# A change to a kernel

A Trainium2 kernel in raw Bass. Each change is traced through the code before it is run; then its result is given, and at the end why.

## The inputs

From the reference program:

~~~python
D_MODEL = 1024
BATCH = 1
SEQ = 512
DEPTH = 1
LRU_WIDTH = 512
LRU_BLOCKS = 8
LRU_BD = LRU_WIDTH // LRU_BLOCKS
LRU_C = 8.0
CONV_W = 4
DIFF_HEADS = 4
DIFF_HD = 64
DIFF_QBLK = 128
SWA_HEADS = 8
SWA_KV_HEADS = 2
SWA_GROUP = SWA_HEADS // SWA_KV_HEADS
SWA_HD = 64
WINDOW = 128
SWA_BLK = WINDOW
N_BRANCHES = 3
BRANCH_WIDTH = 512
REL_BUCKETS = 32
REL_MAX_DIST = 128
N_ATTN_HEADS = DIFF_HEADS + SWA_HEADS
N_EXPERTS = 32
TOP_K = 4
D_FF = 1024
SWIGLU_LIMIT = 7.0
SWIGLU_ALPHA = 1.702
MOE_BLK = 128
NORM_EPS = 1e-6
NEG_INF = -1e30
IN_SPLITS = (LRU_WIDTH, LRU_WIDTH,
             DIFF_HEADS * 2 * DIFF_HD, DIFF_HEADS * 2 * DIFF_HD, DIFF_HEADS * 2 * DIFF_HD,
             SWA_HEADS * SWA_HD, SWA_KV_HEADS * SWA_HD, SWA_KV_HEADS * SWA_HD,
             N_BRANCHES * D_MODEL)
IN_WIDTH = sum(IN_SPLITS)
DN_HEADS = 8
DN_HEAD_DIM = 64
DN_WIDTH = DN_HEADS * DN_HEAD_DIM
DN_CONV = 3
DN_CHUNK = 64
ATT_GROUPS = ((128, 1), (512, 4), (2048, 16))
N_GROUPS = 3
def setup_inputs(seed=0):
    out = dict(first_inputs(seed))
    for name, value in second_inputs(seed + 1).items():
        if name != "x":
            out[name + "_2"] = value
    return out
def setup_inputs(seed=0):
    import zlib
    import numpy as np
    out = dict(_drawn_inputs(seed))
    spreads = {}
    factors = {'norm_mix': 5.698,
     'norm_ffn': 2.866,
     'conv_b': 3.281,
     'lru_ba': 8.0,
     'lru_bx': 8.0,
     'diff_qnorm': 8.0,
     'diff_knorm': 8.0,
     'diff_lambda': 4.247,
     'diff_subln': 38.121,
     'swa_qnorm': 8.0,
     'swa_knorm': 8.0,
     'swa_sinks': 200.0,
     'b_router': 14.574,
     'b1': 8.0,
     'b2': 42.304,
     'dn_out_norm_w_2': 21.092,
     'attn_q_norm_w_2': 23.759,
     'attn_k_norm_w_2': 22.407,
     'norm2_w_2': 6.488}
    for name, (base, spread) in spreads.items():
        noise = np.random.default_rng([zlib.crc32(name.encode()), seed]).standard_normal(out[name].shape)
        drawn = base * np.exp(spread * noise) if base else spread * noise
        out[name] = jnp.asarray(drawn.astype(out[name].dtype))
    for name, factor in factors.items():
        out[name] = (out[name] * factor).astype(out[name].dtype)
    return out
~~~

## The kernel

This version passes the check below. Parts that the changes do not touch are left out, as marked.

~~~python
from contextlib import ExitStack, contextmanager
import math
import numpy as np
import concourse.bass as bass
from concourse import mybir
F32 = mybir.dt.float32
U32 = mybir.dt.uint32
I32 = mybir.dt.int32
F32R = mybir.dt.float32r
BF16 = mybir.dt.bfloat16
ACT = mybir.ActivationFunctionType
ALU = mybir.AluOpType
AX = mybir.AxisListType
P = 128
T = 512
TT = T // P
D = 1024
DK = D // P
# ... lines 19 to 97 left out
def pack_columns(i):
    def col(a):
        return np.asarray(a).reshape(-1, P).T
# ... lines 101 to 120 left out
    for name, (_, n) in COLS.items():
# ... lines 122 to 140 left out
class WeightRing:
    def __init__(self, nc, ctx):
        self.nc = nc
        self.buf, self.part = twin(nc, ctx, "weight_ring", [P, 12, UNIT_F])
        self.loaded = [ctx.enter_context(nc.semaphore(f"weights_loaded{s}")) for s in range(8)]
        self.used = ctx.enter_context(nc.semaphore("weights_used"))
        self.rounded = ctx.enter_context(nc.semaphore("weights_rounded"))
        self.split = ctx.enter_context(nc.semaphore("weights_split"))
# ... lines 149 to 151 left out
        self.done = {"act": 0, "dve": 0}
# ... lines 153 to 155 left out
    def restart(self, at):
        self.base = self.issued = self.taken = self.done["act"] = self.done["dve"] = at
# ... lines 158 to 168 left out
    def view(self, where, slot, dims):
        return where[:, slot, 0:dims[0] * dims[1]].rearrange("p (a b) -> p a b", a=dims[0])
    def slot(self, t):
        return (t - self.base) % self.slots
    def hi_slot(self, t):
        return self.slots + (t - self.base) % (self.slots // 2)
    def landed(self, t):
        return 16 * sum(len(self.units[u][0]) if isinstance(self.units[u][0], list) else 1
                        for u in range(self.base, t + 1) if self.slot(u) == self.slot(t))
    def load(self, sp, n):
        for _ in range(n):
# ... lines 180 to 183 left out
            s = self.slot(t)
            if t - self.base >= self.slots:
                sp.wait_ge(self.used, t - self.base - self.slots + 1)
            view = self.view(self.buf, s, dims)
            if isinstance(source, list):
                w = dims[1] // len(source)
                for g, part in enumerate(source):
                    sp.dma_start(view[:, :, w * g:w * g + w], part).then_inc(self.loaded[s], 16)
            else:
                sp.dma_start(view, source).then_inc(self.loaded[s], 16)
            self.issued += 1
    def landed_before(self, sp):
        sp.nop().then_inc(self.loaded[self.slot(self.issued)], 16)
        self.issued += 1
    def settle(self, sp):
        for t in range(max(self.base, self.issued - self.slots), self.issued):
            sp.wait_ge(self.loaded[self.slot(t)], self.landed(t))
    def ahead(self, who, eng, upto):
        end = len(self.units) if self.limit is None else self.limit
        while self.done[who] <= upto and self.done[who] < end:
            t = self.done[who]
            n = self.size(t)
            full, lo = self.buf[:, self.slot(t), 0:n], self.part[:, self.slot(t), 0:n]
            hi = self.part[:, self.hi_slot(t), 0:n]
            if who == "act":
                eng.wait_ge(self.loaded[self.slot(t)], self.landed(t))
                if t - self.base >= self.slots // 2:
                    eng.wait_ge(self.used, t - self.base - self.slots // 2 + 1)
                self.nc.scalar.activation(hi, full, ACT.Copy).then_inc(self.rounded, 1)
            else:
                eng.wait_ge(self.rounded, t - self.base + 1)
                self.nc.vector.tensor_tensor(lo, full, hi, ALU.subtract).then_inc(self.split, 1)
            self.done[who] += 1
    def take(self, pe):
        t = self.taken
        self.taken += 1
        pe.wait_ge(self.split, t - self.base + 1)
        dims = self.units[t][1]
        return self.view(self.part, self.hi_slot(t), dims), self.view(self.part, self.slot(t), dims)
def cols_of(w, k, c0, n=P):
    return w[0][:, k, c0:c0 + n], w[1][:, k, c0:c0 + n]
def build(nc, a, out):
    ctx = ExitStack()
    with ctx:
        dma_ok = ctx.enter_context(nc.allow_non_contiguous_dma(reason="weight tiles are strided"))
        ring = WeightRing(nc, ctx)
        def sb(stack, name, shape, dt=F32):
            return stack.enter_context(nc.sbuf_tensor(name, shape, dt))
        x_tok, x_part = twin(nc, ctx, "x_tok", [P, TT, D])
        xn_tok, xn_part = twin(nc, ctx, "xn_tok", [P, TT, D])
# ... lines 234 to 236 left out
        small = sb(ctx, "small", [P, 64])
        ps = ctx.enter_context(nc.psum_tensor("ps", [P, 8, 512], F32))
        K = {}
# ... lines 240 to 243 left out
        ident, head_sum, ones = K["ident"], K["head_sum"], K["ones"]
        def col(name, j=0, n=1):
            base, _ = COLS[name]
            return cols[:, base + j:base + j + n]
        @contextmanager
        def stage(*names):
            with ExitStack() as s:
                sems = [s.enter_context(nc.semaphore(n)) for n in names]
                with nc.Block() as block:
                    yield [block] + sems
                nums = [x.num for x in sems]
                nc.all_engine_barrier(sems_to_clear=range(min(nums), max(nums) + 1))
# ... lines 256 to 260 left out
        ring.slots = 4
# ... lines 262 to 269 left out
        ring.add_pair(wide(w_in, 2560), DK, 512, by_rows=False)
# ... lines 271 to 311 left out
        mod_cols = sb(first_block, "mod_cols", [P, 48])
        gate_rows = sb(first_block, "gate_rows", [P, 2, D])
        def reset_ring():
            nums = [s.num for s in ring.loaded + [ring.used, ring.rounded, ring.split]]
            nc.all_engine_barrier(sems_to_clear=range(min(nums), max(nums) + 1))
        mixer = ctx.enter_context(ExitStack())
        hT_hi = sb(mixer, "hT_hi", [P, DK, T], F32R)
        a_scale, gains, minus_lam = small[:, 16:20], small[:, 32:34], small[:, 34:35]
        cond = sb(mixer, "cond", [P, DK])
# ... lines 321 to 345 stand in the diff
                act.wait_ge(small_loaded, 16)
                act.wait_ge(lam_abs, 1)
                nc.scalar.activation(small[:, 20:24], small[:, 20:24], ACT.Exp, scale=-1.0).then_inc(lam_exp, 1)
                act.wait_ge(lam_sums, 1)
                nc.scalar.activation(small[:, 36:38], small[:, 36:38], ACT.Exp).then_inc(lam_exps, 1)
                act.wait_ge(lam_exp, 1)
                nc.scalar.activation(small[:, 20:24], small[:, 20:24], ACT.Ln, bias=col("one")).then_inc(lam_ln, 1)
                for t in range(TT):
                    act.wait_ge(x_loaded[t], 16)
                    nc.scalar.activation(hT_hi[:, 2 * t:2 * t + 2, :].rearrange("p k n -> p (k n)"), x_tok[:, t, :], ACT.Square,
# ... lines 356 to 370 stand in the diff
                for c in range(1, DK):
                    dve.wait_ge(tile_loaded[c], 16)
                    dve.drain()
                    if c < DK - 1:
# ... lines 375 to 383 stand in the diff
                                                       ALU.mult, ALU.max).then_inc(lam_abs, 1)
                        nc.vector.tensor_scalar(key_gain[:, :], col("attn_qnorm"), HD ** -0.5, col("attn_knorm"), ALU.mult, ALU.mult)
                        nc.vector.tensor_scalar(gains[:, 0:1], col("diff_qnorm"), HD ** -0.5, col("diff_knorm"), ALU.mult, ALU.mult)
                        nc.vector.tensor_scalar(gains[:, 1:2], col("swa_qnorm"), HD ** -0.5, col("swa_knorm"), ALU.mult, ALU.mult)
                        lv = [col("diff_lambda", HD * j, HD) for j in range(4)]
                        nc.vector.tensor_tensor(lam_prod[:, 0, :], lv[0], lv[1], ALU.mult)
                        nc.vector.tensor_tensor(lam_prod[:, 1, :], lv[2], lv[3], ALU.mult)
                        dve.drain()
                        nc.vector.tensor_reduce(small[:, 36:38], lam_prod, AX.X, ALU.add).then_inc(lam_sums, 1)
                    if c == 5:
                        dve.wait_ge(lam_exps, 1)
                        nc.vector.tensor_tensor(minus_lam, small[:, 37:38], small[:, 36:37], ALU.subtract)
                        dve.drain()
                        nc.vector.tensor_scalar(minus_lam, minus_lam, -LAMBDA_INIT, None, ALU.add)
                        dve.wait_ge(lam_ln, 1)
                        nc.vector.tensor_scalar(small[:, 24:28], col("lru_lambda", 0, BC), -1.0, 0.0, ALU.mult, ALU.max)
                        dve.drain()
# ... lines 401 to 415 stand in the diff
            bank = lambda k: ps[:, banks[k % len(banks)], :]
            def root(act, halves):
                if halves:
                    act.wait_ge(summed, 1)
                nc.scalar.activation(small[:, 12:16], small[:, 8:12], ACT.Sqrt, scale=1.0 / D, bias=col("eps")).then_inc(rooted, 1)
            def factors(dve, halves):
                if halves:
                    nc.vector.tensor_tensor(small[:, 8:12], small[:, 0:4], small[:, 4:8], ALU.add).then_inc(summed, 1)
                dve.wait_ge(rooted, 1)
                nc.vector.reciprocal(small[:, 8:12], small[:, 12:16])
                dve.drain()
            def rows(dve):
                for t in range(TT):
                    nc.vector.tensor_scalar(xn_tok[:, t, :], x_tok[:, t, :], small[:, 8 + t:9 + t], None, ALU.mult).then_inc(rows_ready, 1)
            def turn(pe, k):
                if k == 0:
                    pe.wait_ge(rows_ready, TT)
                if k >= len(banks):
                    pe.wait_ge(lo_ready, k - len(banks) + 1)
                for t in range(TT):
                    last = nc.tensor.transpose(bank(k)[:, P * t:P * t + P], xn_tok[:, t, P * k:P * k + P], ident)
                last.then_inc(turned, 1)
            def to_hi(act, k):
                if shift is None:
                    act.wait_ge(turned, k + 1)
                    nc.scalar.activation(hi[:, k, :], bank(k), ACT.Identity, scale=scale(k), bias=0.0).then_inc(hi_ready, 1)
# ... lines 442 to 444 left out
                else:
                    act.wait_ge(turned, k + 1)
                    nc.scalar.activation(full[:, k, :], bank(k), ACT.Identity, scale=scale(k), bias=shift(k)).then_inc(full_ready, 1)
                    act.wait_ge(full_ready, k // 2 + 1)
                    nc.scalar.activation(hi[:, k, :], full[:, k, :], ACT.Copy).then_inc(hi_ready, 1)
            def to_lo(dve, k):
                if shift is None:
                    dve.wait_ge(hi_ready, k + 1)
                    nc.vector.scalar_tensor_tensor(lo[:, k, :], bank(k), scale(k), hi[:, k, :], ALU.mult, ALU.subtract).then_inc(lo_ready, 1)
                    return
                if k % 2:
                    dve.wait_ge(turned, k + 1)
                    nc.vector.tensor_scalar(full[:, k, :], bank(k), scale(k), shift(k), ALU.mult, ALU.add).then_inc(odd_ready, 1)
                dve.wait_ge(hi_ready, k + 1)
                nc.vector.tensor_tensor(lo[:, k, :], full[:, k, :], hi[:, k, :], ALU.subtract).then_inc(lo_ready, 1)
            return root, factors, rows, turn, to_hi, to_lo
        in_ring = lambda x: x[:, 6:8, :].rearrange("p s n -> p (s n)").rearrange("p (k t) -> p k t", k=DK)
        hT_full, hT_lo = in_ring(ring.buf), in_ring(ring.part)
# ... lines 463 to 465 left out
        x_flat = x_tok[:, :, :].rearrange("p t d -> p (t d)")
        xn_flat = xn_tok[:, :, :].rearrange("p t d -> p (t d)")
        def chan(buf, at_, n=BC, w=T):
            return buf[:, at_:at_ + n * w].rearrange("p (c t) -> p c t", c=n)
# ... lines 470 to 477 left out
        bias_rows = nc.dram_tensor("bias_rows", (N_BIAS_HEADS, TOEP), F32)
        bias_room = ring.buf[:, 8:12, :].rearrange("p s n -> p (s n)")
        shift_d = bias_room[:, 0:2048].rearrange("p (h x) -> p h x", h=4)
        shift_s = bias_room[:, 2048:4096].rearrange("p (h x) -> p h x", h=8)
        onehot, mask = bias_room[0:BUCKETS, 4096:4096 + TOEP], bias_room[0:N_BIAS_HEADS, 4736:4736 + TOEP]
        rel_bias, rows = bias_room[0:BUCKETS, 5376:5376 + N_BIAS_HEADS], bias_room[0:N_BIAS_HEADS, 5504:5504 + TOEP]
        half = TOEP // 2
# ... lines 485 to 501 stand in the diff
                ring.load(sp, 2)
                sp.wait_ge(bias_summed, 1)
                sp.dma_start(bias_rows.ap(), rows).then_inc(bias_stored, 16)
                sp.wait_ge(bias_stored, 16)
                src = bass.AP(tensor=bias_rows.ap().tensor, offset=0, ap=[[1, P], [TOEP, 4], [1, 512]])
                sp.dma_start(shift_d, src).then_inc(shifted, 16)
                src = bass.AP(tensor=bias_rows.ap().tensor, offset=4 * TOEP + 256, ap=[[1, P], [TOEP, 8], [1, 256]])
                sp.dma_start(shift_s, src).then_inc(shifted, 16)
                ring.load(sp, 4)
                sp.wait_ge(lru_loaded, 32)
            @block.tensor
            def _(pe):
                w = None
                def prod(n):
                    nonlocal w
                    if n % 2 == 0:
                        w = ring.take(pe)
                    if n >= 4:
                        pe.wait_ge(raw_ready, n - 3)
# ... lines 521 to 523 left out
                    last.then_inc(group_ready, 1)
                    if n == 7:
                        pe.wait_ge(group_ready, n + 1)
                        nc.tensor.nop().then_inc(ring.used, 1)
                def gates(c):
                    if c == 0:
                        pe.wait_ge(lru_loaded, 32)
                    pe.wait_ge(conv_ready, c + 1)
                    if c >= 2:
                        pe.wait_ge(gates_done, 2 * c - 2)
                    at = 4 + 2 * (c % 2)
                    nc.tensor.matmul(ps[:, at, :], lru_w[:, 0, c, :], xc[:, c, :], start=True, stop=True)
                    nc.tensor.matmul(ps[:, at + 1, :], lru_w[:, 1, c, :], xc[:, c, :], start=True, stop=True).then_inc(gates_ready, 1)
                def bias_sums():
                    pe.wait_ge(bias_loaded, 48)
# ... lines 539 to 541 left out
                    last.then_inc(bias_ready, 1)
                def flip(j):
                    if j == 0:
                        pe.wait_ge(shifted, 32)
                    if j < 4:
                        pe.wait_ge(gates_done, 6 if j < 2 else 8)
                    else:
                        pe.wait_ge(flip_copied, j - 3)
                    src = shift_d[:, j, :] if j < 4 else shift_s[:, 2 * j - 8:2 * j - 6, :]
# ... lines 551 to 567 stand in the diff
                pe.wait_ge(bias_summed, 1)
                for c in range(BC):
                    gates(c)
                    prod(3 + c)
                prod(7)
                for j in range(8):
                    flip(j)
            @block.scalar
            def _(act):
                def flip_out(j):
                    act.wait_ge(flipped, j + 1)
                    if j < 4:
                        nc.scalar.activation(diff_bias[:, j, :], ps[:, 4 + j, :], ACT.Copy).then_inc(flip_copied, 1)
                    else:
                        nc.scalar.activation(swa_bias[:, 2 * j - 8:2 * j - 6, :], ps[:, j, :].rearrange("p (h x) -> p h x", h=2), ACT.Copy)
                def raw(c):
                    ring.ahead("act", act, first_unit + c // 2 + 1)
                    act.wait_ge(group_ready, c + 1)
# ... lines 586 to 593 stand in the diff
                ring.ahead("act", act, first_unit + 3)
                for c in range(BC):
                    if c == 3:
                        ring.ahead("act", act, first_unit + 4)
                    at = 4 + 2 * (c % 2)
                    act.wait_ge(gates_ready, c + 1)
                    nc.scalar.activation(r_gate[:, c, :], ps[:, at, :], ACT.Sigmoid, bias=col("lru_ba", c)).then_inc(gates_done, 1)
                    nc.scalar.activation(i_gate[:, c, :], ps[:, at + 1, :], ACT.Sigmoid, bias=col("lru_bx", c)).then_inc(gates_done, 1)
                act.wait_ge(gates_done, 2 * BC)
                for c in range(BC):
                    nc.scalar.activation(a_dec[:, c, :], r_gate[:, c, :], ACT.Exp, scale=a_scale[:, c:c + 1]).then_inc(decay_ready, 1)
                for c in range(BC):
                    nc.scalar.activation(mult_[:, c, :], r_gate[:, c, :], ACT.Tanh, scale=a_scale[:, c:c + 1]).then_inc(tanh_ready, 1)
                for c in range(BC):
                    act.wait_ge(square_ready, c + 1)
                    nc.scalar.activation(mult_[:, c, :], mult_[:, c, :], ACT.Sqrt, scale=-1.0).then_inc(mult_ready, 1)
                for c in range(BC):
                    act.wait_ge(group_ready, 5 + c)
                    nc.scalar.activation(gelu[:, c, :], ps[:, c, :], ACT.Gelu_apprx_tanh).then_inc(gelu_ready, 1)
                for j in range(8):
# ... lines 614 to 622 stand in the diff
                for c in range(BC):
                    if c == 1:
                        dve.wait_ge(bias_ready, 1)
                        for j in range(2):
                            nc.vector.tensor_tensor(rows[:, half * j:half * j + half], ps[0:N_BIAS_HEADS, 4 + j, 0:half],
                                                    mask[:, half * j:half * j + half], ALU.add)
                        dve.drain().then_inc(bias_summed, 1)
                    ring.ahead("dve", dve, first_unit + c // 2 + 1)
                    taps = [col("conv_w", 4 * c + k) for k in range(4)]
                    dve.wait_ge(raw_ready, c + 1)
                    nc.vector.tensor_scalar(xc[:, c, :], xp[:, c, 0:T], taps[0], col("conv_b", c), ALU.mult, ALU.add)
# ... lines 634 to 637 left out
                    last.then_inc(conv_ready, 1)
                ring.ahead("dve", dve, first_unit + 3)
                for c in range(BC):
                    if c == 3:
                        ring.ahead("dve", dve, first_unit + 4)
                    dve.wait_ge(gates_done, 2 * c + 2)
                    nc.vector.tensor_tensor(xc[:, c, :], xc[:, c, :], i_gate[:, c, :], ALU.mult)
                dve.drain()
                for c in range(BC):
                    dve.wait_ge(decay_ready, c + 1)
                    nc.vector.tensor_tensor(i_gate[:, c, :], a_dec[:, c, :], a_dec[:, c, :], ALU.mult)
                dve.drain()
                for c in range(BC):
                    dve.wait_ge(tanh_ready, c + 1)
                    nc.vector.scalar_tensor_tensor(mult_[:, c, :], i_gate[:, c, :], 1.0, mult_[:, c, :], ALU.add, ALU.mult)\
                        .then_inc(square_ready, 1)
                for c in range(BC):
                    dve.wait_ge(mult_ready, c + 1)
# ... lines 656 to 659 left out
                for c in range(BC):
                    dve.wait_ge(gelu_ready, c + 1)
                    nc.vector.tensor_tensor(oT[:, 0, c, :], oT[:, 0, c, :], gelu[:, c, :], ALU.mult)
        def attention(units, stats, s_buf, p_turned):
# ... lines 664 to 670 left out
            with stage("scores_ready", "scores_read", "maxima_ready", "exps_ready", "probs_ready", "turned", "turned_read",
# ... lines 672 to 706 left out
                def _(act):
                    for i in range(N + 2):
# ... lines 709 to 714 left out
                        if i < N:
# ... lines 716 to 721 left out
                            for j in range(n):
                                s = s_buf[:, i % 3, pitch * j:pitch * j + w]
                                last = nc.scalar.activation(s, s, ACT.Exp, bias=stats[:, 0, at_[i] + j:at_[i] + j + 1],
# ... lines 725 to 727 left out
                def _(dve):
# ... lines 729 to 737 left out
                    for i in range(N + 3):
                        if i < N:
# ... lines 740 to 746 left out
                            nc.vector.tensor_tensor(s, seg_view(s_bank[i % 2], u), u["bias"], ALU.add).then_inc(scores_read, 1)
# ... lines 748 to 759 left out
                        if 1 <= i <= N:
# ... lines 761 to 771 left out
                            nc.vector.reciprocal(recip, sums)
# ... lines 773 to 784 left out
        def lay_out(elements, batches, units, subs=(), after=(), room_after=None, out_after=None, gate_after=None, lse=False, mods=0):
# ... lines 786 to 796 left out
            for u in range(n_units + 1):
                job(("round", u), "act", 2.0, 3, ("round", u - 1) if u else None, ("prod", last_in[u - 2] + 1, 0) if u >= 2 else None)
                job(("split", u), "dve", 2.4, 3, ("round", u), ("split", u - 1) if u else None)
# ... lines 800 to 929 left out
        def stream(hT, elements, batches, units, order, sq, factors, v_turn, stats, s_buf, p_turned, sub=None, merge=None, side=None, lse_of=None, mods=None):
            N = len(units)
            first_unit = ring.taken
# ... lines 933 to 952 left out
            with stage("group_ready", "bank_free0", "bank_free1", "squared", "summed", "rooted", "factors_ready", "spread_ready",
# ... lines 954 to 995 left out
                if mods is not None:
                    @block.gpsimd
                    def _(pool):
                        for g, at in enumerate(mods["from"]):
                            if g:
                                pool.wait_ge(mod_added, DK * g)
                            if mods["after"][g]:
                                pool.wait_ge(mod_summed, mods["after"][g])
                            nc.gpsimd.memset(mods["sum"][g], 0.0)
                            pool.drain()
                            pool.dma_start(mods["sum"][g][0:1, :], a["b_ada"][0:1, at:at + 512]).then_inc(mod_started, 16)
                            for c in range(DK):
                                n = DK * g + c
                                if c and (mod_rooms[n] == mod_rooms[n - 1]):
                                    pool.wait_ge(mod_added, n)
                                elif c >= 2:
                                    pool.wait_ge(mod_added, n - 1)
                                pool.dma_start(mod_room(n), w_ada[P * c:P * c + P, at:at + 512]).then_inc(mod_loaded[mod_rooms[n]], 16)
                @block.tensor
                def _(pe):
# ... lines 1016 to 1021 left out
                    def prod(e, k):
# ... lines 1023 to 1033 left out
                        if k == steps - 1:
                            last.then_inc(group_ready, 1)
                            if e == len(elements) - 1:
                                pe.wait_ge(group_ready, e + 1)
# ... lines 1038 to 1122 left out
                    def mod_total(g):
# ... lines 1124 to 1130 left out
                        last.then_inc(mod_summed, 1)
# ... lines 1132 to 1157 left out
                def _(act):
# ... lines 1159 to 1163 left out
                    def square(e):
                        b, _ = batch_of[e]
                        act.wait_ge(group_ready, e + 1)
# ... lines 1167 to 1171 left out
                    def out(e):
                        x = elements[e]
                        bank = bank_of(e)
                        act.wait_ge(group_ready, e + 1)
# ... lines 1176 to 1179 left out
                        elif x["kind"] == "k":
                            nc.scalar.activation(room_of(e, x["dst"]), bank, ACT.Identity, scale=x["gain"], bias=0.0).then_inc(bank_free[e % 2], 1)
# ... lines 1182 to 1185 left out
                        elif x["kind"] == "branch":
# ... lines 1187 to 1191 left out
                            nc.scalar.activation(merge["branch"][:, branch_at[e] % 4, :], bank, ACT.Copy, scale=0.5).then_inc(bank_free[e % 2], 1)
                        else:
# ... lines 1194 to 1200 left out
                            nc.scalar.activation(gate_room(e), bank, ACT.Tanh, scale=0.5).then_inc(bank_free[e % 2], 1)
# ... lines 1202 to 1207 left out
                    def square_root(b):
# ... lines 1209 to 1212 left out
                        nc.scalar.activation(root(b)[:, 0:m], ps[:, 2, 0:m], ACT.Sqrt, scale=1.0 / HD, bias=col("eps")).then_inc(rooted, 1)
# ... lines 1214 to 1218 left out
                    def sub_square_root(h):
# ... lines 1220 to 1222 left out
                        nc.scalar.activation(sub["root"][:, 0:TT], ps[:, 2, 0:TT], ACT.Sqrt, scale=1.0 / P, bias=col("eps")).then_inc(rooted, 1)
# ... lines 1224 to 1274 left out
                    def mod_read(g):
                        act.wait_ge(mod_summed, g + 1)
# ... lines 1277 to 1314 left out
                def _(dve):
                    sinks_seen = [0]
                    def sums(b):
                        m = 8 * len(batches[b]["elements"])
                        dve.wait_ge(rooted, sums_before["sum", b] + 1)
# ... lines 1320 to 1335 left out
                    def sub_sums(h):
                        dve.wait_ge(rooted, sums_before["sub_sums", h] + 1)
# ... lines 1338 to 1592 left out
        def merge_branches(hT, sources, mergedT, sig, gated):
            NB = len(sources)
            first_unit = ring.taken
# ... lines 1596 to 1598 left out
                def _(sp):
                    ring.load(sp, 6 * NB)
# ... lines 1601 to 1626 left out
                def _(act):
                    def round_source(n):
                        full, hi, _ = sources[n]
                        nc.scalar.activation(hi, full, ACT.Copy).then_inc(source_rounded, 1)
                    round_source(0)
                    for p in range(2 * NB):
                        ring.ahead("act", act, first_unit + 3 * p + 1)
                        if p % 2 == 0 and p // 2 + 1 < NB:
                            round_source(p // 2 + 1)
                        for m in range(4):
                            i = 4 * p + m
                            ring.ahead("act", act, first_unit + 3 * p + 2 + m // 2)
                            act.wait_ge(gate_ready, i + 1)
                            if i >= 2:
                                act.wait_ge(merged, i - 1)
                            nc.scalar.activation(sig[:, i % 2, :], ps[:, m, :], ACT.Sigmoid).then_inc(sig_ready, 1)
# ... lines 1643 to 1663 left out
        def project_out(srcT, gate, load_x=None, more=()):
            full, hi, lo = srcT
            first_unit = ring.taken
# ... lines 1667 to 1669 left out
                def _(sp):
                    if load_x is not None:
                        sp.dma_start(x_tok[:, :, :], load_x.rearrange("(t p) d -> p t d", p=P)).then_inc(x_loaded, 16)
                    for dst, src in more:
                        sp.dma_start(dst, src).then_inc(more_loaded, 16)
                    ring.load(sp, 4)
                    if more:
                        sp.wait_ge(more_loaded, 16 * len(more))
# ... lines 1678 to 1696 left out
                def _(act):
                    for k in range(DK):
                        nc.scalar.activation(hi[:, k, :], full[:, k, :], ACT.Copy).then_inc(rounded, 1)
                    for j in range(2):
                        ring.ahead("act", act, first_unit + 2 * j + 2)
                        for t in range(TT):
                            act.wait_ge(x_ready, 4 * j + t + 1)
                            nc.scalar.activation(ring.buf[:, 11 - 4 * j, 512 * t:512 * t + 512], x_tok[:, t, 512 * j:512 * j + 512], ACT.Square,
                                                 accum_out=small[:, 4 * j + t:4 * j + t + 1])
# ... lines 1706 to 1778 left out
        def route(norm_sems, tables_loaded, first_rounded, hf_even, hf_odd, h_turned, h_ready, h_stored, turned_logits, logits_copied,
# ... lines 1780 to 1786 left out
            def on_sync(sp, load_ahead):
                sp.dma_start(w_router[:, :, :], a["w_router"][0].rearrange("(k p) e -> p k e", p=P)).then_inc(tables_loaded, 16)
                sp.dma_start(b2_sb[:, :], a["b2"][0]).then_inc(tables_loaded, 16)
                load_ahead(sp)
                for t in range(TT):
                    sp.wait_ge(h_ready, t + 1)
                    sp.dma_start(h_rows[P * t:P * t + P, :], h_out[:, t, :]).then_inc(h_stored, 16)
                ring.settle(sp)
                sp.wait_ge(h_stored, 16 * TT)
# ... lines 1796 to 1798 left out
            def on_tensor(pe):
# ... lines 1800 to 1830 left out
                nc.tensor.matmul(ps[:, 1, 0:E * TT + E], K["before"], chosen[:, :, :].rearrange("p t e -> p (t e)"), start=True, stop=False)
# ... lines 1832 to 1844 left out
            def on_scalar(act, clear_bias):
# ... lines 1846 to 1852 left out
                for k in range(0, DK, 2):
                    act.wait_ge(norm_turned, k + 1)
                    nc.scalar.activation(hfT[:, k, :], ps[:, k % 4, :], ACT.Identity, scale=mod_cols[:, 32 + k:33 + k],
                                         bias=mod_cols[:, 24 + k:25 + k]).then_inc(hf_even, 1)
# ... lines 1857 to 1882 left out
            def on_vector(dve):
# ... lines 1884 to 1972 left out
        def experts_pass(rounds, prefetched, sems, joined, routed=None):
# ... lines 1974 to 2036 left out
            def load_tile(sp, t, o, src, dims):
                rows = dims[0] // 2
                for part in range(2):
                    q, slot, half, _ = t.half(o + part)
# ... lines 2041 to 2047 left out
            def on_sync(sp):
# ... lines 2049 to 2052 left out
                def prologue(t):
# ... lines 2054 to 2057 left out
                    if prefetched:
                        for o in range(4):
                            _, slot, half, _ = t.half(o)
# ... lines 2061 to 2118 left out
            def on_tensor(pe):
# ... lines 2120 to 2199 left out
            def on_scalar(act):
# ... lines 2201 to 2213 left out
                def read_out(t):
                    buf = 1 - t.parity
# ... lines 2216 to 2263 left out
            def on_vector(dve):
# ... lines 2265 to 2396 left out
            def _(pool):
                of_router[1](pool)
                of_pass[1](pool)
                of_rounds[1](pool)
            @block.tensor
            def _(pe):
                of_router[2](pe)
                of_pass[2](pe)
                of_rounds[2](pe)
            @block.scalar
            def _(act):
                of_router[3](act, of_pass[5])
                of_pass[3](act)
                of_rounds[3](act)
                for t in range(TT):
                    act.wait_ge(x_ready, t + 1)
                    nc.scalar.activation(junk[:, t, :], x_tok[:, t, :], ACT.Square, accum_out=small[:, 8 + t:9 + t])
# ... lines 2414 to 2449 left out
        ring.limit = None
# ... lines 2451 to 2485 left out
        first_unit = ring.taken
        x_mid = nc.dram_tensor("x_mid", (T, D), F32).ap()
        with stage(*NORM, "x_stored", "ab_loaded", "w_ab_rounded", "w_ab_ready", "abT_ready", "abT_read", "ab_ready", "ab_biased", "ab_exp", "g_ready", "cum_ready",
# ... lines 2489 to 2495 left out
            norm_root, norm_factors, norm_rows, norm_turn, norm_to_hi, norm_to_lo = norm_steps(
                norm_sems, (2, 3, 4, 5), lambda k: col("norm1", k), None, None, *h1T)
            @block.sync
            def _(sp):
                for _ in range(2):
                    ring.landed_before(sp)
                sp.dma_start(x_mid.rearrange("(t p) d -> p t d", p=P), x_tok[:, :, :]).then_inc(x_stored, 16)
                sp.dma_start(w_ab, w_in2[:, 2048:2080].rearrange("(k p) n -> p k n", p=P)).then_inc(ab_loaded, 16)
                sp.dma_start(masks[:, :, :], a["joins"].rearrange("p (m i) -> p m i", i=HD)).then_inc(ab_loaded, 16)
                ring.load(sp, 8)
                sp.wait_ge(ab_loaded, 32)
                sp.wait_ge(x_stored, 16)
# ... lines 2508 to 3035 left out
        first_unit = ring.taken
# ... lines 3037 to 3039 left out
            def _(sp):
                ring.load(sp, 2)
            @block.tensor
            def _(pe):
                for n, t in enumerate(tiles_in_order):
                    pe.wait_ge(rows_ready, n + 1)
                    for c in range(BC):
                        last = nc.tensor.transpose(ps[:, 4 + n, P * c:P * c + P], v_tok[:, t, P * c:P * c + P], ident)
                    last.then_inc(turned, 1)
            @block.scalar
            def _(act):
                for pair in tile_pairs:
                    nc.scalar.activation(v_tok[:, pair, :], dn_out[:, pair, :], ACT.Square).then_inc(squared, 1)
                act.wait_ge(sums_ready, 1)
                nc.scalar.activation(roots, sums, ACT.Sqrt, scale=1.0 / HD, bias=col("eps")).then_inc(rooted, 1)
                ring.ahead("act", act, first_unit)
                for n, t in enumerate(tiles_in_order):
                    act.wait_ge(turned, n + 1)
                    act.wait_ge(rows_ready, TT)
                    nc.scalar.activation(dn_out[:, :, P * t:P * t + P], ps[:, 4 + n, :].rearrange("p (c n) -> p c n", c=BC), ACT.Copy)
# ... lines 3060 to 3157 left out
        with stage(*NORM, "pads_ready", "up_ready", "raw_ready", "convolved", "gates_ready", "hidden_ready") as (
                block, *norm_sems, pads_ready, up_ready, raw_ready, convolved, gates_ready, hidden_ready):
            norm_lo = norm_sems[-1]
            norm_root, norm_factors, norm_rows, norm_turn, norm_to_hi, norm_to_lo = norm_steps(
                norm_sems, (4, 5, 6, 7), lambda k: col("norm2", k), None, None, *h1T)
            @block.sync
            def _(sp):
                ring.load(sp, FFC)
# ... lines 3166 to 3243 left out
            def _(pe):
                for j in range(ND):
                    w = ring.take(pe)
                    pe.wait_ge(hid_split, j + 1)
                    for t in range(TT):
                        for h in range(2):
                            for k in range(2):
                                tok = slice(P * t, P * t + P)
                                last = product(nc, ps[:, 2 * t + h, :], (hid_hi2[:, j % 4, k, tok], actT_lo[:, 2 * j + k, tok]),
                                               cols_of(w, k, 512 * h, 512), j == 0 and k == 0, j == ND - 1 and k == 1)
                        if j == ND - 1:
                            last.then_inc(down_ready, 1)
                    if j < ND - 1:
                        last.then_inc(ring.used, 1)
            @block.scalar
            def _(act):
                for j in range(ND):
                    if j >= 4:
                        act.wait_ge(ring.used, first_down - ring.base + j - 3)
                    nc.scalar.activation(hid_hi2[:, j % 4], actT[:, 2 * j:2 * j + 2, :], ACT.Copy).then_inc(hid_rounded, 1)
                    ring.ahead("act", act, first_down + j + 1)
            @block.vector
            def _(dve):
                for j in range(ND):
                    dve.wait_ge(hid_rounded, j + 1)
                    nc.vector.tensor_tensor(actT_lo[:, 2 * j:2 * j + 2, :], actT[:, 2 * j:2 * j + 2, :], hid_hi2[:, j % 4], ALU.subtract)\
                        .then_inc(hid_split, 1)
                    ring.ahead("dve", dve, first_down + j + 1)
                for t in range(TT):
                    dve.wait_ge(down_ready, t + 1)
                    nc.vector.tensor_tensor(x_tok[:, t, :], x_tok[:, t, :], ps[:, 2 * t:2 * t + 2, :].rearrange("p b n -> p (b n)"),
                                            ALU.add).then_inc(rows_ready, 1)
            @block.sync
            def _(sp):
                ring.load(sp, ND)
                for t in range(TT):
                    sp.wait_ge(rows_ready, t + 1)
                    sp.dma_start(out[0, P * t:P * t + P, :], x_tok[:, t, :]).then_inc(stored, 16)
                sp.wait_ge(stored, 16 * TT)
# ... lines 3283 to 3316 left out
~~~

## The check

Each version is built for the chip and then run in the instruction-level simulator with its race detector on. The run must end, and the outputs must be finite and agree with the reference within bounds. A version can fail by a data race, a semaphore race, a deadlock, NaN or inf, wrong values, a read of memory that it has not written, or a refusal by the build. The simulator fills memory that was never written with NaN and refuses most reads of bytes that still belong to an earlier tile.

## Change 1, to the kernel above

~~~diff
--- before.py
+++ after.py
@@ -321,25 +321,27 @@
         c_raw = ring.buf[:, 0, 0:DK]
         lam_prod = xn_tok[:, 3, 0:2 * HD].rearrange("p (a b) -> p a b", a=2)
         mod_sum = gate_rows[:, :, :].rearrange("p a d -> p (a d)")
-        with stage("c_loaded", "small_loaded", "const_loaded", *[f"x_loaded{t}" for t in range(TT)], *[f"tile_loaded{c}" for c in range(DK)],
-                   "cond_ready", "mod_summed", "picked", "lam_abs", "lam_exp", "lam_ln", "lam_sums", "lam_exps", "rooted") as (
-                block, c_loaded, small_loaded, const_loaded, x_loaded0, x_loaded1, x_loaded2, x_loaded3,
-                *tile_loaded, cond_ready, mod_summed, picked, lam_abs, lam_exp, lam_ln, lam_sums, lam_exps, rooted):
+        start_sems = ["c_loaded", "small_loaded", "const_loaded", *[f"x_loaded{t}" for t in range(TT)], *[f"tile_loaded{c}" for c in range(DK)],
+                      "cond_ready", "mod_summed", "picked", "mods_ready", "lam_abs", "lam_exp", "lam_ln", "lam_sums", "lam_exps", "rooted", "inverted"]
+        def startup(rows_ready, c_loaded, small_loaded, const_loaded, x_loaded0, x_loaded1, x_loaded2, x_loaded3,
+                    tile_loaded0, tile_loaded1, tile_loaded2, tile_loaded3, tile_loaded4, tile_loaded5, tile_loaded6, tile_loaded7,
+                    cond_ready, mod_summed, picked, mods_ready, lam_abs, lam_exp, lam_ln, lam_sums, lam_exps, rooted, inverted):
             x_loaded = (x_loaded0, x_loaded1, x_loaded2, x_loaded3)
-            @block.sync
-            def _(sp):
+            tile_loaded = (tile_loaded0, tile_loaded1, tile_loaded2, tile_loaded3, tile_loaded4, tile_loaded5, tile_loaded6, tile_loaded7)
+            halves_of = lambda x, h: x.rearrange("p (a n) -> p a n", a=2)[:, :, 512 * h:512 * h + 512]
+            chunks_of = lambda x, h: x.rearrange("p (a k) -> p a k", a=2)[:, :, 4 * h:4 * h + 4]
+            def on_sync(sp):
                 sp.dma_start(c_raw, a["columns"][:, 0:DK]).then_inc(c_loaded, 16)
                 for c in range(DK):
                     sp.dma_start(ring.buf[:, 4 + c, :], w_ada[P * c:P * c + P, 0:2048]).then_inc(tile_loaded[c], 16)
                     if c == 1:
                         sp.dma_start(cols[:, :], a["columns"]).then_inc(small_loaded, 16)
-                for t in range(TT):
-                    sp.dma_start(x_tok[:, t, :], a["x"][0, P * t:P * t + P, :]).then_inc(x_loaded[t], 16)
+                        for t in range(TT):
+                            sp.dma_start(x_tok[:, t, :], a["x"][0, P * t:P * t + P, :]).then_inc(x_loaded[t], 16)
                 sp.wait_ge(c_loaded, 16)
                 sp.wait_ge(cond_ready, 1)
                 ring.load(sp, 2)
-            @block.scalar
-            def _(act):
+            def on_scalar(act):
                 act.dma_start(const[:, :], a["const"]).then_inc(const_loaded, 16)
                 act.wait_ge(c_loaded, 16)
                 nc.scalar.activation(cond[:, :], c_raw, ACT.Silu).then_inc(cond_ready, 1)
@@ -356,15 +358,17 @@
                                          accum_out=small[:, t:t + 1])
                 act.drain()
                 nc.scalar.activation(small[:, 4:8], small[:, 0:4], ACT.Sqrt, scale=1.0 / D, bias=col("eps")).then_inc(rooted, 1)
-            @block.tensor
-            def _(pe):
-                pe.wait_ge(const_loaded, 16)
-                for b in range(16):
-                    pe.wait_ge(mod_summed, b // 8 + 1)
-                    last = nc.tensor.matmul(ps[:, 0, b:b + 1], mod_sum[:, P * b:P * b + P], ones[:, 0:1], start=True, stop=True)
-                last.then_inc(picked, 1)
-            @block.vector
-            def _(dve):
+                act.wait_ge(inverted, 1)
+                for t in range(TT):
+                    nc.scalar.activation(xn_tok[:, t, :], x_tok[:, t, :], ACT.Identity, scale=small[:, 8 + t:9 + t], bias=0.0).then_inc(rows_ready, 1)
+                act.wait_ge(mod_summed, 2)
+            def on_tensor(pe):
+                for h in range(2):
+                    pe.wait_ge(mod_summed, h + 1)
+                    for b in (*range(4 * h, 4 * h + 4), *range(8 + 4 * h, 12 + 4 * h)):
+                        last = nc.tensor.matmul(ps[:, 3, b:b + 1], mod_sum[:, P * b:P * b + P], ones[:, 0:1], start=True, stop=True)
+                    last.then_inc(picked, 1)
+            def on_vector(dve):
                 dve.wait_ge(cond_ready, 1)
                 dve.wait_ge(tile_loaded[0], 16)
                 nc.vector.tensor_scalar(mod_sum, ring.buf[:, 4, :], cond[:, 0:1], None, ALU.mult)
@@ -375,9 +379,12 @@
                         nc.vector.scalar_tensor_tensor(mod_sum, ring.buf[:, 4 + c, :], cond[:, c:c + 1], mod_sum, ALU.mult, ALU.add)
                     else:
                         for h in range(2):
-                            part = slice(1024 * h, 1024 * h + 1024)
-                            nc.vector.scalar_tensor_tensor(mod_sum[:, part], ring.buf[:, 4 + c, part], cond[:, c:c + 1], mod_sum[:, part],
-                                                           ALU.mult, ALU.add).then_inc(mod_summed, 1)
+                            nc.vector.scalar_tensor_tensor(halves_of(mod_sum, h), halves_of(ring.buf[:, 4 + c, :], h), cond[:, c:c + 1],
+                                                           halves_of(mod_sum, h), ALU.mult, ALU.add).then_inc(mod_summed, 1)
+                    if c == 4:
+                        dve.wait_ge(rooted, 1)
+                        nc.vector.reciprocal(small[:, 8:12], small[:, 4:8])
+                        dve.drain().then_inc(inverted, 1)
                     if c == 2:
                         dve.wait_ge(small_loaded, 16)
                         nc.vector.scalar_tensor_tensor(small[:, 20:24], col("lru_lambda", 0, BC), -1.0, col("lru_lambda", 0, BC),
@@ -401,15 +408,14 @@
                         nc.vector.tensor_tensor(small[:, 24:28], small[:, 24:28], small[:, 20:24], ALU.add)
                         dve.drain()
                         nc.vector.tensor_scalar(a_scale, small[:, 24:28], -8.0, None, ALU.mult)
-                dve.wait_ge(picked, 1)
-                nc.vector.tensor_tensor(mod_cols[:, 0:16], ps[:, 0, 0:16], col("b_ada", 0, 16), ALU.add)
+            def columns(dve, h):
+                dve.wait_ge(picked, h + 1)
+                nc.vector.tensor_tensor(chunks_of(mod_cols[:, 0:16], h), chunks_of(ps[:, 3, 0:16], h), chunks_of(col("b_ada", 0, 16), h), ALU.add)
                 dve.drain()
-                nc.vector.scalar_tensor_tensor(mod_cols[:, 8:16], mod_cols[:, 8:16], 1.0, col("norm_mix", 0, 8), ALU.add, ALU.mult)
-                dve.wait_ge(rooted, 1)
-                nc.vector.reciprocal(small[:, 8:12], small[:, 4:8])
-                dve.drain()
-                for t in range(TT):
-                    nc.vector.tensor_scalar(xn_tok[:, t, :], x_tok[:, t, :], small[:, 8 + t:9 + t], None, ALU.mult)
+                nc.vector.scalar_tensor_tensor(mod_cols[:, 8 + 4 * h:12 + 4 * h], mod_cols[:, 8 + 4 * h:12 + 4 * h], 1.0, col("norm_mix", 4 * h, 4),
+                                               ALU.add, ALU.mult)
+                dve.drain().then_inc(mods_ready, 1)
+            return on_sync, on_scalar, on_tensor, on_vector, columns, const_loaded, mod_summed, mods_ready
         NORM = ["norm_summed", "norm_rooted", "norm_rows", "norm_turned", "norm_full", "norm_odd", "norm_hi", "norm_lo"]
         def norm_steps(sems, banks, scale, shift, full, hi, lo):
             summed, rooted, rows_ready, turned, full_ready, odd_ready, hi_ready, lo_ready = sems
@@ -485,17 +491,26 @@
         first_unit = ring.taken
         with stage(*NORM, "lru_loaded", "group_ready", "raw_ready", "conv_ready", "gates_ready", "gates_done", "decay_ready",
                    "tanh_ready", "square_ready", "mult_ready", "gelu_ready",
-                   "xp_ready", "bias_loaded", "bias_ready", "bias_summed", "bias_stored", "shifted", "flipped", "flip_copied") as (
-                block, *norm_sems, lru_loaded, group_ready, raw_ready, conv_ready, gates_ready, gates_done, decay_ready,
-                tanh_ready, square_ready, mult_ready, gelu_ready,
-                xp_ready, bias_loaded, bias_ready, bias_summed, bias_stored, shifted, flipped, flip_copied):
+                   "xp_ready", "bias_loaded", "bias_ready", "bias_summed", "bias_stored", "shifted", "flipped", "flip_copied", "half_split",
+                   *start_sems) as (
+                block, *sems):
+            norm_sems = sems[0:len(NORM)]
+            (lru_loaded, group_ready, raw_ready, conv_ready, gates_ready, gates_done, decay_ready, tanh_ready, square_ready, mult_ready, gelu_ready,
+             xp_ready, bias_loaded, bias_ready, bias_summed, bias_stored, shifted, flipped, flip_copied, half_split) = sems[len(NORM):-len(start_sems)]
+            start_sync, start_scalar, start_tensor, start_vector, start_columns, const_loaded, mod_summed, mods_ready = startup(
+                norm_sems[2], *sems[-len(start_sems):])
             norm_lo = norm_sems[-1]
+            first_lo = ring.view(ring.part, ring.slot(first_unit), (DK, 256))
+            first_full = ring.view(ring.buf, ring.slot(first_unit), (DK, 256))
+            first_hi = ring.view(ring.part, ring.hi_slot(first_unit), (DK, 256))
             _, _, _, norm_turn, norm_to_hi, norm_to_lo = norm_steps(
                 norm_sems, (4, 5, 6, 7), lambda k: mod_cols[:, 8 + k:9 + k], lambda k: mod_cols[:, k:k + 1], hT_full, *hT)
             @block.sync
             def _(sp):
+                start_sync(sp)
                 sp.dma_start(lru_w[:, 0], a["lru_a"].rearrange("p (c j) -> p c j", c=BC)).then_inc(lru_loaded, 16)
                 sp.dma_start(lru_w[:, 1], a["lru_x"].rearrange("p (c j) -> p c j", c=BC)).then_inc(lru_loaded, 16)
+                sp.wait_ge(mod_summed, 2)
                 sp.dma_start(onehot, a["bucket_onehot"]).then_inc(bias_loaded, 16)
                 sp.dma_start(mask, a["bucket_mask"]).then_inc(bias_loaded, 16)
                 sp.dma_start(rel_bias, a["rel_bias"]).then_inc(bias_loaded, 16)
@@ -551,17 +566,22 @@
                     nc.tensor.matmul(ps[:, 4 + j % 4, :], K["flip"], src, start=True, stop=True).then_inc(flipped, 1)
                 def first_two():
                     nonlocal w
-                    norm_turn(pe, 0)
-                    norm_turn(pe, 1)
-                    w = ring.take(pe)
+                    for k in range(4):
+                        norm_turn(pe, k)
+                    start_tensor(pe)
+                    pe.wait_ge(half_split, 1)
+                    w = first_hi, first_lo
                     for k in range(DK):
-                        if k + 2 < DK:
-                            norm_turn(pe, k + 2)
+                        if 4 <= k + 3 < DK:
+                            norm_turn(pe, k + 3)
+                        if k == 4:
+                            w = ring.take(pe)
                         pe.wait_ge(norm_lo, k + 1)
                         for n in range(2):
                             last = product(nc, ps[:, n, :], cols_of(w, k, P * n), (hT[0][:, k, :], hT[1][:, k, :]), k == 0, k == DK - 1)
                             if k == DK - 1:
                                 last.then_inc(group_ready, 1)
+                pe.wait_ge(const_loaded, 16)
                 first_two()
                 bias_sums()
                 prod(2)
@@ -586,8 +606,11 @@
                     if c == 0:
                         act.wait_ge(xp_ready, 1)
                     nc.scalar.activation(xp[:, c, 3:3 + T], ps[:, c % 4, :], ACT.Copy).then_inc(raw_ready, 1)
+                start_scalar(act)
                 ring.ahead("act", act, first_unit)
                 for k in range(DK):
+                    if k % 4 == 0:
+                        act.wait_ge(mods_ready, k // 4 + 1)
                     norm_to_hi(act, k)
                 for c in range(BC):
                     raw(c)
@@ -614,9 +637,16 @@
                     flip_out(j)
             @block.vector
             def _(dve):
-                nc.vector.engine_nop().then_inc(norm_sems[2], TT)
-                ring.ahead("dve", dve, first_unit)
-                for k in range(DK):
+                start_vector(dve)
+                start_columns(dve, 0)
+                dve.wait_ge(ring.rounded, 1)
+                nc.vector.tensor_tensor(first_lo[:, 0:4, :], first_full[:, 0:4, :], first_hi[:, 0:4, :], ALU.subtract).then_inc(half_split, 1)
+                norm_to_lo(dve, 0)
+                start_columns(dve, 1)
+                norm_to_lo(dve, 1)
+                nc.vector.tensor_tensor(first_lo[:, 4:8, :], first_full[:, 4:8, :], first_hi[:, 4:8, :], ALU.subtract).then_inc(ring.split, 1)
+                ring.done["dve"] += 1
+                for k in range(2, DK):
                     norm_to_lo(dve, k)
                 nc.vector.memset(xp[:, :, 0:3], 0.0)
                 dve.drain().then_inc(xp_ready, 1)
~~~

### Trace

Step 1. Hunks in order.
- The start stage becomes `startup(...)`, sharing the semaphores of the next stage. `mods_ready` and `inverted` are new, and the x loads move to c == 1.
- ScalarE now writes `xn_tok` (increments `rows_ready`), then waits for `mod_summed` 2.
- TensorE picks move from bank 0 to bank 3, in two halves.
- DVE splits tile 7 into interleaved halves; the reciprocal moves to c == 4.
- `columns(dve, h)` reads bank 3 and writes `mod_cols` by half.
- The stage takes 54 semaphores, `half_split` included. SP gains the start loads and a wait.
- `first_two` turns four tiles first, then picks, then multiplies with half of unit 0.
- ScalarE waits on `mods_ready`; DVE splits unit 0 in halves by hand.

Step 2. Do the halves name the same columns? `halves_of` with h=0 covers 0..511 and 1024..1535; h=1 covers 512..1023 and 1536..2047. The picks use b = 0..3, 8..11, then 4..7, 12..15, and P*b gives those same ranges. `chunks_of` gives columns 0-3 and 8-11, then 4-7 and 12-15, and `norm_mix` takes 4h..4h+3 against `mod_cols` 8+4h. All agree.

Step 3. Could the start sequence deadlock? DVE at c=4 waits `rooted`. ScalarE reaches it after `lam_abs`, `lam_sums` (both c=2), its own `lam_exp` and the x loads. No wait there depends on c=4 or later, and `lam_exps` and `lam_ln` are issued before `rooted`. DVE then drains into `inverted`; ScalarE writes four rows, so `rows_ready` reaches 4 = TT, the value that `turn` waits for. The removed `engine_nop` had supplied that value. This closes.

Step 4. `xn_tok` slot 3 holds `lam_prod`, read by the c=2 reduction. ScalarE overwrites it only after `inverted`, a drain increment at c=4. The x reads stand behind `act.wait_ge(x_loaded[t], 16)`. Both close.

Step 5. Ring memory. `c_raw` lies in slot 0; `ring.load(sp, 2)` waits `cond_ready`, after the Silu that reads it. Tiles sit in slots 4..11. If `twin` gives two names for one memory (its body is left out), the hi slot 4 covers tile 0; `act.wait_ge(mod_summed, 2)` precedes `ring.ahead`. `hT_full` (slots 6, 7) is written after `mods_ready`, later than tiles 2 and 3. The `bias_room` loads (slots 8..11) follow `sp.wait_ge(mod_summed, 2)`, after the last tile read. Ordered. The `lru_w` loads have no such wait and now precede the old barrier's place; where `lru_w` lies is left out, so nothing is concluded.

Step 6. Split of unit 0. DVE waits `ring.rounded` 1, subtracts rows 0..3 and increments `half_split`; after `norm_to_lo(1)` it subtracts rows 4..7 and increments `ring.split`, then sets `done`. TensorE uses k=0..3 after `half_split`, and `ring.take` at k=4 waits split 1. Later `ahead` for unit 1 waits rounded 2. The count holds, provided the first unit equals the base, which the stage being the first consumer suggests.

Step 7. Turn order. Turns 0..3 need no `lo_ready`. At k=1 `turn(4)` needs `lo_ready` 1; at k=4 `turn(7)` needs 4. DVE makes lo 0 after `mods_ready` 1, then `columns(1)` needs `picked` 2, which TensorE issues before waiting on `half_split`. ScalarE at k=4 needs `mods_ready` 2, issued after lo 0. ScalarE at k=1 needs the odd tile that `norm_to_lo(1)` makes after `columns(1)`; no cycle. Lo 1 lies before `ring.split`, and the split needs nothing later.

Step 8. Bank 3. Is TensorE kept away while DVE reads? TensorE: `pe.wait_ge(mod_summed, h + 1)`, eight matmuls into `ps[:, 3, b:b + 1]`, `last.then_inc(picked, 1)`. DVE: `dve.wait_ge(picked, h + 1)`, then a `tensor_tensor` reading `chunks_of(ps[:, 3, 0:16], h)`.
- DVE issues tile 7 half 0 (`mod_summed` 1), then half 1 (`mod_summed` 2), then `columns(dve, 0)`, whose wait is `picked` 1.
- TensorE does the half 0 picks on value 1, sets `picked` 1, and at value 2 starts columns 4..7 and 12..15.
- The second picks wait only on `mod_summed` 2, which DVE raises before its bank 3 read. `picked` 1 orders the read after the first eight matmuls and not against the next eight. Nothing that TensorE waits for follows the read.

So TensorE writes columns 4-7 and 12-15 of bank 3 while DVE may read columns 0-3 and 8-11, on the same 128 partitions. The Trainium skill's PSUM page says that a TensorE write and a VectorE read in one bank and quadrant collide even at disjoint columns, raise an error and corrupt the read, and that guarding goes by bank, not address.

Step 9. Is the overlap reachable in time? The first picks can finish during DVE's 1024-element half 1. When that half ends, `mod_summed` 2 releases TensorE, and DVE passes to its read with `picked` 1 already met. Both start together. If TensorE is late with its transposes instead, the first eight picks end, `picked` 1 releases DVE, and TensorE goes straight on to the second eight, since `mod_summed` is 2 already. Either way the two meet.

Step 10. Remaining neighbours. The values in bank 3 are single `start=True` products, so cleared bits lose no sum. Bank 3's next user, `prod(3)`, comes behind `conv_ready`, after both column reads. `mod_cols` halves are disjoint bytes. The ScalarE Identity with a per-partition scale is legal, and so is the strided 4-byte PSUM read on DVE. `const_loaded` is awaited by TensorE before the first transpose uses `ident`.

Step 11. Weighing. Counts, halves and ring reuse hold. The one fault met is the unordered bank 3 access: the second picks against `columns(dve, 0)`, before any norm output. The doubt is whether the checker counts disjoint columns of one bank as a conflict; otherwise the values are right. The forecast is a PSUM bank conflict reported as a data race.

Verdict before the run: it fails with a data race (chance of passing: 27 in 100).

### Result

The version failed with a data race.

~~~text
PsumBankConflict: PSUM bank conflict (core 0): DVE READ(ps) and the earlier PE WRITE(ps) both use PSUM bank 3, partitions 0-31, and nothing orders them: the earlier instruction is PE instruction #32 and engine DVE is only synchronized with PE instructions through #24.
Prior Instruction I-134 :  PE Matmult out=[dt.float32@ps_set+1551:[[4096, 128], [1, 1]]] in=[dt.float32@const_set+384:[[1154, 128], [1, 1]], dt.float32@gate_rows_set+1920:[[2048, 128], [1, 128]]] start_tensor_calc=True stop_tensor_calc=True tile_size=(128, 128) tile_position=(0, 0)  update:S[picked]++1
Current Instruction I-581 : DVE TensorTensor wait:S[picked]>=1 out=[dt.float32@mod_cols_set:[[48, 128], [8, 2], [1, 4]]] in=[dt.float32@ps_set+1536:[[4096, 128], [8, 2], [1, 4]], dt.float32@cols_set+24:[[661, 128], [8, 2], [1, 4]]] op=AluOpType.add 
~~~

## Trying a fix

Step 8 found this: PE #32 writes offset 1551, bank 3 column 15, the last second-half pick; `picked` 1 covers PE only through #24, sixteen transposes plus eight picks. DVE's read at 1536 needs another bank; `2 + h` gives each half its own, without a wait.

~~~diff
--- before.py
+++ after.py
@@ -367,5 +367,5 @@
                     pe.wait_ge(mod_summed, h + 1)
                     for b in (*range(4 * h, 4 * h + 4), *range(8 + 4 * h, 12 + 4 * h)):
-                        last = nc.tensor.matmul(ps[:, 3, b:b + 1], mod_sum[:, P * b:P * b + P], ones[:, 0:1], start=True, stop=True)
+                        last = nc.tensor.matmul(ps[:, 2 + h, b:b + 1], mod_sum[:, P * b:P * b + P], ones[:, 0:1], start=True, stop=True)
                     last.then_inc(picked, 1)
             def on_vector(dve):
@@ -411,5 +411,5 @@
             def columns(dve, h):
                 dve.wait_ge(picked, h + 1)
-                nc.vector.tensor_tensor(chunks_of(mod_cols[:, 0:16], h), chunks_of(ps[:, 3, 0:16], h), chunks_of(col("b_ada", 0, 16), h), ALU.add)
+                nc.vector.tensor_tensor(chunks_of(mod_cols[:, 0:16], h), chunks_of(ps[:, 2 + h, 0:16], h), chunks_of(col("b_ada", 0, 16), h), ALU.add)
                 dve.drain()
                 nc.vector.scalar_tensor_tensor(mod_cols[:, 8 + 4 * h:12 + 4 * h], mod_cols[:, 8 + 4 * h:12 + 4 * h], 1.0, col("norm_mix", 4 * h, 4),
~~~

Half 0 is picked into and read from bank 2, half 1 bank 3. The turns hold banks 4 to 7 and the first two products banks 0 and 1. `prod(2)`, which likely reuses bank 2, follows `norm_lo` 8, after both reads. No count changes. The remaining risk is a fault hidden so far, such as the `lru_w` loads, whose place is left out; it weighs less than the clear bank separation. Chance of passing: 85 in 100.

The patched version passed the check.

The run confirms that separate banks satisfy the check; nothing was run on a chip. The patch cures the fault: half 0's read meets no half 1 write in its bank. It adds no wait and gives up only a few columns of bank 2, free until its next user. "needs another bank" is too strong: a TensorE wait for `mods_ready` 1 before the second picks would also order them. The matmuls of `prod` are left out, but `raw` reads `ps[:, c % 4, :]` after `group_ready` c + 1, which bears out that `prod(2)` uses bank 2.

## Why change 1 failed

The rule that decides is by bank and quadrant, as the Trainium skill's PSUM page has it: a TensorE write and a VectorE read there must be ordered even where their bytes differ. In the older kernel one `picked` followed all sixteen matmuls, so the read came after every write. On a chip (not run) an actual overlap would raise the collision error and can corrupt the read.

The trace in hindsight. Step 8 decided it, naming the bank, both engines and the missing order; step 9 gave a plausible overlap in time, but its "Either way the two meet" claims more than the code or the run shows. The result settles the doubt of step 11: disjoint columns of one bank count as a conflict. Step 5 left `lru_w` open, and step 7's odd-tile wait of ScalarE rests on left-out lines of `to_hi`; step 6 leaned on a suggestion about the ring base. The patched version passes with those parts unchanged.

To carry over. When one PSUM result is split in halves so that reading starts early, check that the next half's matmuls target another bank or another quadrant, or wait for the read; disjoint columns of one bank and quadrant do not separate TensorE from VectorE or ScalarE.
